# A change to a kernel

A Trainium2 kernel in Tile. Each change is traced through the code before it is run; then its result is given, and at the end why.

## The inputs

From the reference program:

~~~python
D_MODEL = 1024
BATCH = 1
SEQ = 2048
DEPTH = 2
N_A_LAYERS = DEPTH // 2
N_B_LAYERS = DEPTH - N_A_LAYERS
LRU_WIDTH = D_MODEL * 3 // 2
LRU_BLOCKS = 16
LRU_BLOCK_W = LRU_WIDTH // LRU_BLOCKS
CONV_WIDTH = 4
LRU_C = 8.0
N_Q_HEADS = 16
N_KV_HEADS = 2
GROUP = N_Q_HEADS // N_KV_HEADS
HEAD_DIM = 64
ATT_WIDTH = N_Q_HEADS * HEAD_DIM
WINDOW = 128
BLOCK = 128
EPS = 1e-6
kernel_name = "yoco_rglru_swa_sink_alibi_trunk"
_drawn_inputs = setup_inputs
def setup_inputs(seed: int = 0) -> dict:
    key = jax.random.key(seed)
    ks = jax.random.split(key, 20)
    nA, nB, R, D = N_A_LAYERS, N_B_LAYERS, LRU_WIDTH, D_MODEL
    f32 = jnp.float32
    nrm = lambda k, shape, s: jax.random.normal(k, shape, f32) * s
    x = jax.random.normal(ks[0], (BATCH, SEQ, D), f32)
    a_norm_g = 1.0 + nrm(ks[1], (nA, D), 0.02)
    a_w_in = nrm(ks[2], (nA, D, 2 * R), D ** -0.5)
    a_conv_w = nrm(ks[3], (nA, CONV_WIDTH, R), CONV_WIDTH ** -0.5)
    a_conv_b = nrm(ks[4], (nA, R), 0.01)
    a_gate_r_w = nrm(ks[5], (nA, LRU_BLOCKS, LRU_BLOCK_W, LRU_BLOCK_W), LRU_BLOCK_W ** -0.5)
    a_gate_r_b = nrm(ks[6], (nA, R), 0.01)
    a_gate_i_w = nrm(ks[7], (nA, LRU_BLOCKS, LRU_BLOCK_W, LRU_BLOCK_W), LRU_BLOCK_W ** -0.5)
    a_gate_i_b = nrm(ks[8], (nA, R), 0.01)
    a8 = jax.random.uniform(ks[9], (nA, R), f32, 0.9, 0.999)
    a0 = a8 ** (1.0 / LRU_C)
    a_lambda = jnp.log(a0) - jnp.log1p(-a0)
    a_w_out = nrm(ks[10], (nA, R, D), R ** -0.5)
    kv_norm_g = 1.0 + nrm(ks[11], (D,), 0.02)
    w_kv = nrm(ks[12], (D, 2 * N_KV_HEADS * HEAD_DIM), D ** -0.5)
    k_norm_g = 1.0 + nrm(ks[13], (HEAD_DIM,), 0.02)
    b_norm_g = 1.0 + nrm(ks[14], (nB, D), 0.02)
    b_w_in = nrm(ks[15], (nB, D, 2 * ATT_WIDTH), D ** -0.5)
    q_norm_g = 1.0 + nrm(ks[16], (nB, HEAD_DIM), 0.02)
    sinks = nrm(ks[17], (nB, N_Q_HEADS), 0.5)
    b_w_out = nrm(ks[18], (nB, ATT_WIDTH, D), ATT_WIDTH ** -0.5)
    return {"x": x, "a_norm_g": a_norm_g, "a_w_in": a_w_in, "a_conv_w": a_conv_w,
            "a_conv_b": a_conv_b, "a_gate_r_w": a_gate_r_w, "a_gate_r_b": a_gate_r_b,
            "a_gate_i_w": a_gate_i_w, "a_gate_i_b": a_gate_i_b, "a_lambda": a_lambda,
            "a_w_out": a_w_out, "kv_norm_g": kv_norm_g, "w_kv": w_kv, "k_norm_g": k_norm_g,
            "b_norm_g": b_norm_g, "b_w_in": b_w_in, "q_norm_g": q_norm_g, "sinks": sinks,
            "b_w_out": b_w_out}
def setup_inputs(seed=0):
    import zlib
    import numpy as np
    out = dict(_drawn_inputs(seed))
    spreads = {}
    factors = {'a_norm_g': 5.232,
     'a_gate_r_b': 8.0,
     'a_gate_i_b': 8.0,
     'kv_norm_g': 8.0,
     'k_norm_g': 8.0,
     'b_norm_g': 8.0,
     'q_norm_g': 8.0,
     'sinks': 64.0}
    for name, (base, spread) in spreads.items():
        noise = np.random.default_rng([zlib.crc32(name.encode()), seed]).standard_normal(out[name].shape)
        drawn = base * np.exp(spread * noise) if base else spread * noise
        out[name] = __import__('jax').numpy.asarray(drawn.astype(out[name].dtype))
    for name, factor in factors.items():
        out[name] = (out[name] * factor).astype(out[name].dtype)
    return out
~~~

## The kernel

This version passes the check below. Parts that the changes do not touch are left out, as marked.

~~~python
import itertools
import math
from contextlib import ExitStack
import numpy as np
import concourse.bass as bass
import concourse.tile as tile
from concourse import mybir
from concourse.masks import make_identity
from concourse._compat import with_exitstack
F32 = mybir.dt.float32
F16 = mybir.dt.float16
BF16 = mybir.dt.bfloat16
I32 = mybir.dt.int32
U32 = mybir.dt.uint32
AF = mybir.ActivationFunctionType
ALU = mybir.AluOpType
AX = mybir.AxisListType
P = 128
S = 2048
D = 1024
R = 1536
NB = S // P
KD = D // P
KR = R // P
CH = 512
NCH = S // CH
NTRI = 4
HEADS = 16
HD = 64
EPS = 1e-6
GCOLS = 576
NEG = -3.0e38
GAP_QK, GAP_SOFT, GAP_PT, NORM_AT, SPLIT_AT = 700.0, 8000.0, 9500.0, 0, 5
RATE = (3, 2, 2, 2)
LN2_15 = 15.0 * math.log(2.0)
DEBUG = ()
@with_exitstack
def trunk(ctx, tc, x, wA, gw, par, gains, woA, wkv, wB, woB, vec, alib, out, dbg=None):
    nc = tc.nc
    dbg = dbg or {}
    act, dve, pool, pe = nc.scalar, nc.vector, nc.gpsimd, nc.tensor
    cp = ctx.enter_context(tc.tile_pool(name="cp", bufs=1))
    wp = ctx.enter_context(tc.tile_pool(name="wp", bufs=1))
    xpool = ExitStack()
    xp = xpool.enter_context(tc.tile_pool(name="xn", bufs=1))
    tmp = [xp]
    dr = ctx.enter_context(tc.tile_pool(name="dr", bufs=1, space=bass.MemoryType.DRAM))
    psA = ExitStack()
    tpb = [2]
    psum = [psA.enter_context(tc.tile_pool(name="psA", bufs=1, space=bass.MemoryType.PSUM))]
    id16 = xp.tile([P, P], F16, name="id16")
    make_identity(nc, id16)
    id32 = xp.tile([P, P], F32, name="id32")
    make_identity(nc, id32)
    ones = cp.tile([P, P], F32, name="ones")
    dve.memset(ones, 1.0)
    mhalf = cp.tile([P, HEADS], F32, name="mhalf")
    dve.memset(mhalf, -0.5)
    gain = xp.tile([P, 3 * KD], F32, name="gain")
    nc.sync.dma_start(gain, gains)
    gabs = xp.tile([P, 3 * KD], F32, name="gabs")
    dve.scalar_tensor_tensor(gabs, gain, -1.0, gain, ALU.mult, ALU.max)
    pr = xp.tile([P, KR, 8], F32, name="pr")
    nc.sync.dma_start(pr, par.rearrange("p (t c) -> p t c", c=8))
    yD = dr.tile([NB, P, KR, P], F32, name="yD")
    x1D = dr.tile([NB, P, D], F32, name="x1D")
    def pst(shape, dt, tag, name, bufs):
        return psum[0].tile(shape, dt, tag=tag, name=name, bufs=bufs)
    cnt = [0]
    def uniq(s):
        cnt[0] += 1
        return f"{s}_{cnt[0]}"
    def floor2(mx, n, keep):
        tp = pst([n, P], F32, "tp", uniq("f2t"), 2)
        pe.transpose(tp, mx, id32)
        m1 = xp.tile([n, 1], F32, tag="f2m", name=uniq("f2m"), bufs=2)
        dve.tensor_reduce(m1, tp, AX.X, ALU.max)
        m2 = xp.tile([n, 1], F32, tag="f2n", name=uniq("f2n"), bufs=2)
        dve.tensor_scalar(m2, m1, 1e-30, None, ALU.max)
        m3 = xp.tile([n, 1], F32, tag="f2o", name=uniq("f2o"), bufs=2)
        dve.tensor_scalar(m3.bitcast(U32), m2.bitcast(U32), 0x7F800000, None, ALU.bitwise_and)
        dg = xp.tile([n, n], F32, tag="f2d", name=uniq("f2d"), bufs=2)
# ... lines 83 to 86 left out
    def col(name, n=1):
        return tmp[0].tile([P, n], F32, tag=f"{name}{n}", name=uniq(name), bufs=2)
    def mm(o, lhsT, rhs, start, stop):
        pe.matmul(o, lhsT, rhs, start=start, stop=stop, skip_group_check=True)
    cb2 = xp.tile([P, 2], F32, name="cb2")
    cneg = xp.tile([P, KR], F32, name="cneg")
    chalf = xp.tile([P, KR], F32, name="chalf")
    def conv_bounds():
        cabs = xp.tile([P, KR, 5], F32, name="cabs")
        dve.scalar_tensor_tensor(cabs, pr[:, :, 0:5], -1.0, pr[:, :, 0:5], ALU.mult, ALU.max)
        csum = xp.tile([P, KR], F32, name="csum")
        dve.tensor_reduce(csum, cabs[:, :, 0:4], AX.X, ALU.add)
        cmx = xp.tile([P, 2], F32, name="cmx")
        dve.tensor_reduce(cmx[:, 0:1], csum, AX.X, ALU.max)
        dve.tensor_reduce(cmx[:, 1:2], cabs[:, :, 4], AX.X, ALU.max)
        floor2(cmx, 2, cb2)
    def decay():
        nlam = xp.tile([P, KR], F32, name="nlam")
        lamv = pr[:, :, 7]
        dve.tensor_scalar(nlam, lamv, -1.0, None, ALU.mult)
        nal = xp.tile([P, KR], F32, name="nal")
        dve.tensor_tensor(nal, nlam, lamv, ALU.min)
        ee = xp.tile([P, KR], F32, name="ee")
        act.activation(ee, nal, AF.Exp)
        e2 = xp.tile([P, KR], F32, name="e2")
        dve.tensor_scalar(e2, ee, 2.0, None, ALU.add)
        e3 = xp.tile([P, KR], F32, name="e3")
        dve.reciprocal(e3, e2)
        sv = xp.tile([P, KR], F32, name="sv")
        dve.tensor_tensor(sv, ee, e3, ALU.mult)
        s2 = xp.tile([P, KR], F32, name="s2")
        dve.tensor_tensor(s2, sv, sv, ALU.mult)
        hn = xp.tile([P, KR], F32, name="hn")
        dve.tensor_scalar(hn, s2, 1.0 / 17.0, 1.0 / 15.0, ALU.mult, ALU.add)
        for d in (13, 11, 9, 7, 5, 3, 1):
            dve.tensor_tensor(hn, hn, s2, ALU.mult)
            dve.tensor_scalar(hn, hn, 1.0 / d, None, ALU.add)
        dve.tensor_tensor(hn, hn, sv, ALU.mult)
        sp = xp.tile([P, KR], F32, name="sp")
        dve.tensor_scalar(sp, nlam, 0.0, None, ALU.max)
        dve.scalar_tensor_tensor(sp, hn, 2.0, sp, ALU.mult, ALU.add)
        dve.tensor_scalar(cneg, sp, -8.0, None, ALU.mult)
        dve.tensor_scalar(chalf, sp, 4.0, None, ALU.mult)
    def wtile(name):
        return wp.tile([P, 2, 3072], F16, tag="W", name=name, bufs=4)
    def absmax_rows(src, nk, gcol, dest):
        a = col("amx", nk)
        dve.tensor_reduce(a, src, AX.X, ALU.max, apply_absolute_value=True)
        dve.tensor_tensor(a, a, gabs[:, gcol : gcol + nk], ALU.mult)
        dve.tensor_reduce(dest, a, AX.X, ALU.max)
    def row_scales(nk, gcol, inv):
        gs = col("gs", nk)
        dve.tensor_scalar(gs, gain[:, gcol : gcol + nk], inv, 16384.0, ALU.mult, ALU.mult)
        return gs
    def split_flat(src, scale, hi, lo):
        act.activation(hi, src, AF.Copy, scale=scale)
        dve.scalar_tensor_tensor(lo, src, scale, hi, ALU.mult, ALU.subtract)
    def rstd10(ss):
        var = col("var")
        dve.tensor_scalar(var, ss, 1.0 / D, EPS, ALU.mult, ALU.add)
        rs = col("rs")
        pool.tensor_tensor(rs, var, mhalf[:, 0:1], ALU.pow)
        r10 = col("r10")
        dve.tensor_scalar(r10, rs, 1024.0, None, ALU.mult)
        return r10
    def normalize(xb, hi, lo):
        ss = col("ss")
        act.activation(lo.bitcast(BF16), xb, AF.Square, accum_out=ss)
        split_flat(xb, rstd10(ss), hi, lo)
    def transpose_to(parts, dest):
        for w in range(2):
            tp = pst([P, KD, P], F16, "tp", uniq("xt"), tpb[0])
            for k in range(KD):
                pe.transpose(tp[:, k], parts[w][:, k * P : (k + 1) * P], id16)
            if w == 0:
                act.copy(dest[:, w], tp)
            else:
                dve.tensor_copy(dest[:, w], tp)
    def flip(src, dest):
        nc.sync.dma_start_transpose(dest, src)
    def run_side(side, n):
        for _ in range(n):
            if next(side, None) is None:
                return
    def drain(g):
        for _ in g or ():
            pass
    PASSES = ((0, 0), (0, 1), (1, 0))
    p1pool = ExitStack()
    p1 = p1pool.enter_context(tc.tile_pool(name="p1", bufs=1, side="right"))
    ymx = xp.tile([P, NCH, KR], F32, name="ymx")
    xnT = [xp.tile([P, 2 * KD * CH], F16, name=f"xnT{c}") for c in range(NCH)]
    xnV = [t.rearrange("p (w k n) -> p w k n", w=2, k=KD) for t in xnT]
    uhist = xp.tile([P, KR, 3], F32, name="uhist")
    hlast = xp.tile([P, KR], F32, name="hlast")
    def stx(name, shape, dt=F32):
        return p1.tile(shape, dt, tag="st", name=uniq(name), bufs=3)
    def load_x(c, b, dst):
        nc.sync.dma_start(dst, x[c * CH + b * P : c * CH + (b + 1) * P, :])
    def turn_x(c, b, parts):
        transpose_to(parts, xnV[c][:, :, :, b * P : (b + 1) * P])
    def xparts(i):
        if i % 2 == 0:
            t = p1.tile([P, 2, D], F16, tag="xhl", name=uniq("xhl"), bufs=1)
            return t[:, 0], t[:, 1]
        return tuple(p1.tile([P, D], F16, tag=f"ri{w}", name=uniq("xri"), bufs=4) for w in range(2))
    def norm_chunk(c):
        for b in range(CH // P):
            xb = stx("xb", [P, D])
            load_x(c, b, xb)
            yield 1
            t = p1.tile([P, 2, D], F16, tag="xhl", name=uniq("xhl"), bufs=1)
            normalize(xb, t[:, 0], t[:, 1])
            flip(t.rearrange("p w d -> p (w d)"), xnV[c].rearrange("p w k n -> p (w k) n")[:, :, b * P : (b + 1) * P])
            yield 1
    def prep_part(g, part, W):
        st = []
        for h in range(2):
            t = stx("st", [P, 4, 384])
            c0 = part * R + g * 384
            nc.sync.dma_start(
                t, wA[:, c0 : c0 + 384].rearrange("(k p) c -> p k c", p=P)[:, 4 * h : 4 * h + 4]
            )
            st.append(t)
        yield 1
        mx = col("mx", 2)
        for h in range(2):
            absmax_rows(st[h], 4, 4 * h, mx[:, h : h + 1])
            yield 1
        m = col("m")
        dve.tensor_reduce(m, mx, AX.X, ALU.max)
        pw = col("pw%d" % part)
        floor2(m, 1, pw)
        inv = col("inv")
        dve.reciprocal(inv, pw)
        gs = row_scales(KD, 0, inv)
        w = wtile(uniq("w")).rearrange("p a (k c) -> p a k c", k=KD)
        W["w%d" % part], W["p%d" % part] = w, pw
        for k in range(KD):
            split_flat(st[k // 4][:, k % 4], gs[:, k : k + 1], w[:, 0, k], w[:, 1, k])
            if k % 2:
                yield 1
    def prep_gates(g, W):
        st = stx("gst", [P, 2 * GCOLS])
        nc.sync.dma_start(st, gw[g])
        yield 1
        m = col("m")
        dve.tensor_reduce(m, st, AX.X, ALU.max, apply_absolute_value=True)
        yield 1
        pw = col("pwg")
        floor2(m, 1, pw)
        inv = col("inv")
        dve.reciprocal(inv, pw)
        sc = col("gsc")
        dve.tensor_scalar(sc, inv, 16384.0, None, ALU.mult)
        w = p1.tile([P, 2, 2, GCOLS], F16, tag="gw", name=uniq("gw"), bufs=2)
        for i in range(2):
            split_flat(st[:, i * GCOLS : (i + 1) * GCOLS], sc, w[:, 0, i], w[:, 1, i])
            yield 1
        W["gt"], W["pg"] = w, pw
    def scales_x(g, W):
        px = W["p0"]
        b1 = col("b1")
        dve.tensor_scalar(b1, px, cb2[:, 0:1], 4096.0, ALU.mult, ALU.mult)
        b2 = col("b2")
        dve.scalar_tensor_tensor(b2, cb2[:, 1:2], 2.0, b1, ALU.mult, ALU.add)
        pb = col("pb")
        dve.tensor_scalar(pb.bitcast(U32), b2.bitcast(U32), 0x7F800000, None, ALU.bitwise_and)
        ipb = col("ipb")
        dve.reciprocal(ipb, pb)
        cws = col("cws")
        dve.tensor_scalar(cws, ipb, px, 1.0 / 1024.0, ALU.mult, ALU.mult)
        cbs = col("cbs")
        dve.tensor_scalar(cbs, ipb, 16384.0, None, ALU.mult)
        cw = xp.tile([P, 3, 5], F32, tag="cwS", name=uniq("cwS"), bufs=2)
        dve.tensor_scalar(cw[:, :, 0:4], pr[:, 3 * g : 3 * g + 3, 0:4], cws, None, ALU.mult)
        dve.tensor_scalar(cw[:, :, 4:5], pr[:, 3 * g : 3 * g + 3, 4:5], cbs, None, ALU.mult)
        isig = col("isig")
        dve.tensor_scalar(isig, pb, 2.0**-14, None, ALU.mult)
        W["cw"], W["isig"], W["pb"] = cw, isig, pb
    def scales_g(W):
        rsc = col("rsc")
        dve.tensor_scalar(rsc, W["pb"], W["pg"], 2.0**-28, ALU.mult, ALU.mult)
        gsc = col("gsc2")
        dve.tensor_scalar(gsc, W["p1"], 2.0**-24, None, ALU.mult)
        W["rsc"], W["gsc"] = rsc, gsc
    def prep(g, W):
        yield from prep_part(g, 0, W)
        scales_x(g, W)
        yield from prep_part(g, 1, W)
        yield from prep_gates(g, W)
        scales_g(W)
    def proj(w, j, c, name):
        o = pst([P, CH], F32, "mm", name, 6)
        n = 0
        for wi, xi in PASSES:
            for k in range(KD):
                mm(o, w[:, wi, k, j * P : (j + 1) * P], xnV[c][:, xi, k, :], n == 0, n == 3 * KD - 1)
                n += 1
        return o
    def unit(g, c, W, last=False):
        xs, hls, gss = [], [], []
        def inx(j):
            t = 3 * g + j
            o = proj(W["w0"], j, c, uniq("pu"))
            u = p1.tile([P, CH + 3], F32, tag="u", name=uniq("u"), bufs=3)
            act.copy(u[:, 3:], o)
            if c == 0:
                pool.memset(u[:, 0:3], 0.0)
            else:
                pool.tensor_copy(u[:, 0:3], uhist[:, t])
            if c + 1 < NCH:
                pool.tensor_copy(uhist[:, t], u[:, CH : CH + 3])
            xc = p1.tile([P, CH], F32, tag="xc", name=uniq("xc"), bufs=4)
            cw = W["cw"]
            dve.tensor_scalar(xc, u[:, 0:CH], cw[:, j, 0:1], cw[:, j, 4:5], ALU.mult, ALU.add)
            for d in range(1, 4):
                dve.scalar_tensor_tensor(xc, u[:, d : d + CH], cw[:, j, d : d + 1], xc, ALU.mult, ALU.add)
            hl = p1.tile([P, 2, CH], F16, tag="hl", name=uniq("hl"), bufs=4)
            act.copy(hl[:, 0], xc)
            dve.tensor_tensor(hl[:, 1], xc, hl[:, 0], ALU.subtract)
            xs.append(xc)
            hls.append(hl)
        def ing(j):
            o = proj(W["w1"], j, c, uniq("pg"))
            gs = p1.tile([P, CH], F32, tag="gs", name=uniq("gs"), bufs=4)
            act.activation(gs, o, AF.Sigmoid, scale=W["gsc"])
            dve.scalar_tensor_tensor(gs, o, W["gsc"], gs, ALU.mult, ALU.mult)
            gss.append(gs)
        def gate(w):
            gt = W["gt"]
            o = [pst([P, CH], F32, "mm", uniq("pr"), 6) for _ in range(3)]
            for j in range(3):
                for n, (wi, xi) in enumerate(PASSES):
                    mm(o[j], gt[:, wi, w, j * P : (j + 1) * P], hls[j][:, xi], n == 0, False)
            for n, (wi, xi) in enumerate(PASSES):
                mm(o[0][96:128], gt[:, wi, w, 384:416], hls[1][:, xi], False, n == 2)
                mm(o[1][0:64], gt[:, wi, w, 416:480], hls[0][:, xi], False, n == 2)
            for n, (wi, xi) in enumerate(PASSES):
                mm(o[1][64:128], gt[:, wi, w, 480:544], hls[2][:, xi], False, n == 2)
                mm(o[2][0:32], gt[:, wi, w, 544:576], hls[1][:, xi], False, n == 2)
            row = []
            for j in range(3):
                t = 3 * g + j
                v = p1.tile([P, CH], F32, tag=f"ri{w}", name=uniq("ri"), bufs=4)
                act.activation(v, o[j], AF.Sigmoid, bias=pr[:, t, 5 + w : 6 + w], scale=W["rsc"])
                row.append(v)
            return row
        def decayed(ra):
            qs = []
            for j in range(3):
                t = 3 * g + j
                q = p1.tile([P, CH], F32, tag="q", name=uniq("q"), bufs=3)
                act.activation(q, ra[j], AF.Tanh, scale=chalf[:, t : t + 1])
                qs.append(q)
            for j in range(3):
                t = 3 * g + j
                act.activation(ra[j], ra[j], AF.Exp, scale=cneg[:, t : t + 1])
            for j in range(3):
                act.activation(qs[j], qs[j], AF.Sqrt)
            return qs
        def recur(j, a, i, q):
            t = 3 * g + j
            dve.scalar_tensor_tensor(i, xs[j], W["isig"], i, ALU.mult, ALU.mult)
            dve.scalar_tensor_tensor(q, a, 1.0, q, ALU.add, ALU.mult)
            dve.tensor_tensor(i, i, q, ALU.mult)
            h = p1.tile([P, CH], F32, tag="h", name=uniq("h"), bufs=2)
            init = 0.0 if c == 0 else hlast[:, t : t + 1]
            dve.tensor_tensor_scan(h, a, i, init, ALU.mult, ALU.add)
            if c + 1 < NCH:
                pool.tensor_copy(hlast[:, t : t + 1], h[:, CH - 1 : CH])
            return h
        def emit_y(j, h):
            t = 3 * g + j
            gs = gss[j]
            dve.tensor_tensor(gs, h, gs, ALU.mult)
            dve.tensor_reduce(ymx[:, c, t : t + 1], gs, AX.X, ALU.max, apply_absolute_value=True)
            pool.dma_start(
                yD[4 * c : 4 * c + 4, :, t, :].rearrange("b p n -> p b n"),
                gs.rearrange("p (b n) -> p b n", n=P),
            )
        for j in range(3):
            inx(j)
            yield 1
        if not last:
            for j in range(3):
                ing(j)
# ... lines 374 to 377 left out
            for j in range(3):
                emit_y(j, recur(j, r[j], i[j], q[j]))
        else:
            ing(0)
            yield 1
# ... lines 383 to 392 left out
    part0 = prep_part(0, 0, W0)
    xs2 = [wtile(f"xs{i}").rearrange("p a c -> p (a c)").bitcast(F32) for i in range(2)]
    xb0 = [xs2[b // 3][:, (b % 3) * D : (b % 3 + 1) * D] for b in range(6)]
    load_x(0, 0, xb0[0])
    load_x(0, 1, xb0[1])
    next(part0)
    load_x(0, 2, xb0[2])
    load_x(0, 3, xb0[3])
    parts = {}
    for b in range(4):
        parts[b] = xparts(b)
        normalize(xb0[b], *parts[b])
        if b > 0:
            turn_x(0, b - 1, parts[b - 1])
        if b < 2:
            next(part0)
        if b == 1:
            next(part0)
    turn_x(0, 3, parts[3])
    drain(part0)
    conv_bounds()
    scales_x(0, W0)
    def first_side():
        yield from prep_part(0, 1, W0)
        yield from prep_gates(0, W0)
        decay()
        scales_g(W0)
    def side0():
        for c in range(1, NCH):
            yield from norm_chunk(c)
            yield "chunk"
    def w_out_scale():
        omx = xp.tile([P, KR], F32, name="omx")
        for k in range(KR):
            st = stx("wst", [P, D])
            nc.sync.dma_start(st, woA[k * P : (k + 1) * P, :])
            yield 1
            dve.tensor_reduce(omx[:, k : k + 1], st, AX.X, ALU.max, apply_absolute_value=True)
        om = col("m")
        dve.tensor_reduce(om, omx, AX.X, ALU.max)
        yield 1
        floor2(om, 1, pwo)
        iwo = xp.tile([P, 1], F32, name="iwo")
        dve.reciprocal(iwo, pwo)
        dve.tensor_scalar(swo, iwo, 16384.0, None, ALU.mult)
    wo = []
    def w_out_prep(q):
        w = wtile(uniq("wo")).rearrange("p a (k c) -> p a k c", k=3)
        wo.append(w)
        for k in range(3):
            st = stx("wst", [P, D])
            nc.sync.dma_start(st, woA[(3 * q + k) * P : (3 * q + k + 1) * P, :])
            yield 1
            split_flat(st, swo, w[:, 0, k], w[:, 1, k])
    def y_scale(c):
        ym = col("m")
        dve.tensor_reduce(ym, ymx[:, c], AX.X, ALU.max)
        floor2(ym, 1, py[c])
        iy = col("iy")
        dve.reciprocal(iy, py[c])
        dve.tensor_scalar(sy[c], iy, 16384.0, None, ALU.mult)
        dve.tensor_scalar(cA[c], py[c], pwo, 2.0**-28, ALU.mult, ALU.mult)
    pwo = xp.tile([P, 1], F32, name="pwo")
    swo = xp.tile([P, 1], F32, name="swo")
    py, sy, cA = ([xp.tile([P, 1], F32, name=f"{n}{c}") for c in range(NCH)] for n in ("py", "sy", "cA"))
    W = W0
    for g in range(NTRI):
        Wn = {}
        if g == 0:
            side = itertools.chain(first_side(), side0())
        elif g + 1 < NTRI:
            side = prep(g + 1, Wn)
        else:
            side = itertools.chain(w_out_scale(), w_out_prep(0), w_out_prep(1))
        for c in range(NCH):
            last = g == NTRI - 1 and c == NCH - 1
            if last:
                drain(side)
                side = w_out_prep(2)
            if g == 0 and c == NCH - 1:
                side = prep(1, Wn)
            for _ in unit(g, c, W, last):
                run_side(side, RATE[g] if not (g == 0 and c == 0) else 5)
            if g == 0 and c + 1 < NCH:
                while next(side, "chunk") != "chunk":
                    pass
            if g == NTRI - 1 and not last and c > 0:
                y_scale(c - 1)
        drain(side)
        W = Wn
    y_scale(NCH - 2)
    drain(w_out_prep(3))
    y_scale(NCH - 1)
    p1pool.close()
    bw = ctx.enter_context(tc.tile_pool(name="bw", bufs=1, side="right", reuse_waits="tile"))
    wq = [bw.tile([P, 2, 2, 2 * D], F16, name=f"wq{i}") for i in range(4)]
    wk = bw.tile([P, 2, KD, 256], F16, name="wk")
    vecs = bw.tile([P, 144], F32, name="vecs")
    xT = [bw.tile([P, 2 * KD, P], F16, name=f"xT{i}") for i in range(2)]
    nc.sync.dma_start(vecs, vec)
    pB = {k: bw.tile([P, 1], F32, name=f"pw_{k}") for k in ("kv", "q", "g", "o")}
    swb = bw.tile([P, 1], F32, name="swb")
    def out_block(b):
        c = b // 4
        base = xnT[b % 3].bitcast(F32)
        yb = base[:, 0 : KR * P]
        nc.sync.dma_start(yb, yD[b].rearrange("p t n -> p (t n)"))
        xb = base[:, KR * P : KR * P + D]
        nc.sync.dma_start(xb, x[b * P : (b + 1) * P, :])
        h0 = 2 * (KR * P + D)
        yh = [xnT[b % 3][:, h0 + i * KR * P : h0 + (i + 1) * KR * P] for i in range(2)]
        split_flat(yb, sy[c], *yh)
        o = [pst([P, CH], F32, "mm", uniq("po"), 6) for _ in range(2)]
        for lo, hi in ((0, 9), (9, KR)):
            for n in range(2):
                i = 0
                for t in range(lo, hi):
                    for yi, wi in PASSES:
                        mm(
                            o[n],
                            yh[yi][:, t * P : (t + 1) * P],
                            wo[t // 3][:, wi, t % 3, n * CH : (n + 1) * CH],
                            t == 0 and yi == 0 and wi == 0,
                            t == KR - 1 and wi == 1,
                        )
                yield 1
        for n in range(2):
            xs_ = xb[:, n * CH : (n + 1) * CH]
            dve.scalar_tensor_tensor(xs_, o[n], cA[c], xs_, ALU.mult, ALU.add)
        pool.dma_start(x1D[b], xb)
    stg = [0]
    def bstage(n):
        stg[0] += 1
        return xnT[3].bitcast(F32)[:, (stg[0] % 2) * 2048 : (stg[0] % 2) * 2048 + n]
    def prep_rows(load, pieces, nk, gcol, key):
        mx = col("bmx", pieces)
# ... lines 529 to 547 left out
    def load_kv(i):
        st = bstage(KD * 256).rearrange("p (k c) -> p k c", k=KD)
        nc.sync.dma_start(st, wkv.rearrange("(k p) c -> p k c", p=P))
        return st, wk[:, 0], wk[:, 1]
    def load_wB(half):
        def f(i):
            st = bstage(2 * D).rearrange("p (k c) -> p k c", k=2)
            nc.sync.dma_start(
                st, wB[2 * i * P : (2 * i + 2) * P, half * D : (half + 1) * D].rearrange("(k p) c -> p k c", p=P)
            )
            v = wq[i][:, :, :, half * D : (half + 1) * D]
            return st, v[:, 0], v[:, 1]
        return f
    def w_outB_scale():
        omb = col("omb", 4)
        for i in range(4):
            st = bstage(2 * D)
            nc.sync.dma_start(
                st.rearrange("p (k c) -> p k c", k=2),
                woB[2 * i * P : (2 * i + 2) * P, :].rearrange("(k p) c -> p k c", p=P),
            )
            yield 1
            dve.tensor_reduce(omb[:, i : i + 1], st, AX.X, ALU.max, apply_absolute_value=True)
        m = col("m")
        dve.tensor_reduce(m, omb, AX.X, ALU.max)
        yield 1
        floor2(m, 1, pB["o"])
        iwb = col("inv")
        dve.reciprocal(iwb, pB["o"])
        dve.tensor_scalar(swb, iwb, 16384.0, None, ALU.mult)
    side = itertools.chain(
        prep_rows(load_kv, 1, KD, KD, "kv"),
        prep_rows(load_wB(0), 4, 2, 2 * KD, "q"),
        prep_rows(load_wB(1), 4, 2, 2 * KD, "g"),
        w_outB_scale(),
    )
    for b in range(NB):
        for _ in out_block(b):
            run_side(side, 2 if b else 0)
        if b == NB - 3:
            drain(side)
            fx = xnT[3].bitcast(F32)[:, 0:D]
            nc.sync.dma_start(fx, x1D[0])
            fh = xnT[3][:, 2 * D : 4 * D]
            normalize(fx, fh[:, 0:D], fh[:, D : 2 * D])
            flip(fh, xT[0])
    xpool.close()
    psA.close()
    psum[0] = ctx.enter_context(tc.tile_pool(name="psB", bufs=1, space=bass.MemoryType.PSUM, reuse_waits="tile"))
    p3 = ctx.enter_context(tc.tile_pool(name="p3", bufs=1, reuse_waits="tile"))
    tmp[0] = p3
    wob = [wtile(uniq("wob")).rearrange("p a b -> p (a b)") for _ in range(3)]
    yhl = wob[2][:, 4 * D : 6 * D]
    ppx = wtile("ppx").rearrange("p a b -> p (a b)")
    xhl = ppx[:, 0 : 2 * D]
    pT = ppx[:, 2 * D : 4 * D].rearrange("p (w h n) -> p w h n", w=2, h=8)
    pU = ppx[:, 4 * D : 6 * D].rearrange("p (w h n) -> p w h n", w=2, h=8)
    def orow(wi, k):
        i = 3 * wi + k % 3 if k < 6 else 2 * wi + k - 6
        return wob[k // 3][:, i * D : (i + 1) * D]
    def prep_out(k):
        stw = p3.tile([P, D], F32, tag="f4", name=uniq("wst"), bufs=2)
        nc.sync.dma_start(stw, woB[k * P : (k + 1) * P, :])
        split_flat(stw, swb, orow(0, k), orow(1, k))
    gg = p3.tile([P, HD], F32, name="gg")
    dve.scalar_tensor_tensor(gg, vecs[:, 0:64], 0.125, vecs[:, 64:128], ALU.mult, ALU.mult)
    ggm = p3.tile([P, 1], F32, name="ggm")
    dve.tensor_reduce(ggm, gg, AX.X, ALU.max, apply_absolute_value=True)
    dve.tensor_scalar(ggm, ggm, 2.0**-20, None, ALU.max)
    pgg = p3.tile([P, 1], F32, name="pgg")
    dve.tensor_scalar(pgg.bitcast(U32), ggm.bitcast(U32), 0x7F800000, None, ALU.bitwise_and)
    igg = p3.tile([P, 1], F32, name="igg")
    dve.reciprocal(igg, pgg)
    gk = p3.tile([P, HD], F32, name="gk")
    dve.tensor_scalar(gk, gg, igg, 2048.0, ALU.mult, ALU.mult)
    qsc = p3.tile([P, HEADS], F32, name="qsc")
    ssc = p3.tile([P, HEADS], F32, name="ssc")
# ... lines 625 to 628 left out
    iss = p3.tile([P, 1], F32, name="iss")
    dve.tensor_scalar(iss, igg, 2.0**15, None, ALU.mult)
    al = p3.tile([P, 2 * P], F32, name="al")
    nc.sync.dma_start(al, alib)
    dve.tensor_scalar(al, al, iss, None, ALU.mult)
    negt = p3.tile([P, P], F32, name="negt")
    pool.affine_select(negt, ones, [[1, P]], ALU.is_gt, 0.0, base=0, channel_multiplier=-1)
    mask = p3.tile([P, P], I32, name="mask")
    dve.tensor_copy(mask, negt)
    dve.tensor_scalar(negt, negt, NEG, None, ALU.mult)
    def eps_of(key, name):
        i = p3.tile([P, 1], F32, name=name + "i")
        dve.reciprocal(i, pB[key])
        e = p3.tile([P, 1], F32, name=name)
        dve.tensor_scalar(i, i, 2.0**24, None, ALU.mult)
        dve.tensor_tensor(e, i, i, ALU.mult)
        dve.tensor_scalar(e, e, EPS, None, ALU.mult)
        return e
    epsk = eps_of("kv", "epsk")
    epsq = eps_of("q", "epsq")
    gscB = p3.tile([P, 1], F32, name="gscB")
    dve.tensor_scalar(gscB, pB["g"], 2.0**-24, None, ALU.mult)
    cB = p3.tile([P, 1], F32, name="cB")
    dve.tensor_scalar(cB, pB["o"], pB["kv"], 2.0**-31, ALU.mult, ALU.mult)
    st = [dict() for _ in range(NB)]
    def proj3(o, xt, w, n0, n1):
        i = 0
        for xi, wi in PASSES:
            for k in range(KD):
                mm(o, xt[:, xi * KD + k, :], w(wi, k)[:, n0:n1], i == 0, i == 3 * KD - 1)
                i += 1
                if i % 4 == 0:
                    yield 4 * (n1 - n0) / 2.4
    def qrow(wi, k):
        return wq[k // 2][:, wi, k % 2, :]
    def kvrow(wi, k):
        return wk[:, wi, k, :]
    def fetch(b):
        xb = p3.tile([P, D], F32, tag="x1", name=uniq("x1"), bufs=4)
        nc.sync.dma_start(xb, x1D[b])
        st[b]["x1"] = xb
    def norm(b):
        normalize(st[b]["x1"], xhl[:, 0:D], xhl[:, D : 2 * D])
        flip(xhl, xT[b % 2])
    def project(b):
        d = st[b]
        xt = xT[b % 2]
        kv = pst([P, 256], F32, "mm", uniq("pkv"), 3)
        yield from proj3(kv, xt, kvrow, 0, 256)
        kn = p3.tile([P, 2, HD], F32, tag="kn", name=uniq("kn"), bufs=1)
        kss = col("kss", 2)
# ... lines 680 to 685 left out
        kd = p3.tile([P, 2, 2, 2, HD], F16, tag="kd", name=uniq("kd"), bufs=1)
# ... lines 687 to 692 left out
        kt = p3.tile([P, 2, 2, 2, P], F16, tag="kT", name=uniq("kT"), bufs=2)
        flip(
            kd.rearrange("p h w r d -> p (h w r d)"), kt.rearrange("p h w r n -> p (h w) r n")[:, :, 1, :]
        )
        if b == 0:
            pool.memset(kt[:, :, :, 0, :], 0.0)
        else:
            pool.tensor_copy(kt[:, :, :, 0, :], st[b - 1]["kT"][:, :, :, 1, :])
        d["kT"] = kt
        v32 = p3.tile([P, 2, HD], F32, tag="v32", name=uniq("v32"), bufs=2)
        act.activation(v32, kv[:, 128:256].rearrange("p (h d) -> p h d", h=2), AF.Copy, scale=2.0**-21)
        vt = p3.tile([P, 2, 2, 2, HD], F16, tag="vt", name=uniq("vt"), bufs=2)
        act.copy(vt[:, 0, :, 0], v32)
        pool.tensor_tensor(vt[:, 0, :, 1], v32, vt[:, 0, :, 0], ALU.subtract)
        vd = p3.tile([P, 2, HD], F32, tag="vd", name=uniq("vd"), bufs=1)
        if b == 0:
            pool.tensor_scalar(vd, v32, -1.0, None, ALU.mult)
        else:
            pool.tensor_tensor(vd, st[b - 1]["v32"], v32, ALU.subtract)
        act.copy(vt[:, 1, :, 0], vd)
        pool.tensor_tensor(vt[:, 1, :, 1], vd, vt[:, 1, :, 0], ALU.subtract)
        d["v32"], d["vt"] = v32, vt
        qn = p3.tile([P, HEADS, HD], F32, tag="f4", name=uniq("qn"), bufs=2)
        qh = p3.tile([P, HEADS, 2, HD], F16, tag="qh", name=uniq("qh"), bufs=1)
        sq = qh.rearrange("p h r d -> p (h r d)").bitcast(F32)
        qss = col("qss", HEADS)
        for n in range(2):
            o = pst([P, CH], F32, "mm", uniq("pq"), 3)
            yield from proj3(o, xt, qrow, n * CH, n * CH + CH)
            sl = qn[:, 8 * n : 8 * n + 8].rearrange("p h d -> p (h d)")
            act.activation(sq[:, n * CH : n * CH + CH], o, AF.Square)
# ... lines 724 to 733 left out
    def split_q(b):
        d = st[b]
        qn, qh = d["qn"], d["qh"]
        act.copy(qh[:, :, 0], qn)
        dve.tensor_tensor(qh[:, :, 1], qn, qh[:, :, 0], ALU.subtract)
        qT = p3.tile([P, HEADS, P], F16, tag="qT", name=uniq("qT"), bufs=1)
        flip(qh.rearrange("p h r d -> p (h r d)"), qT)
        d["qT"] = qT
    def project_gate(b):
        d = st[b]
        xt = xT[b % 2]
        gs = p3.tile([P, D], F32, tag="gs", name=uniq("gs"), bufs=2)
        for n in range(2):
            o = pst([P, CH], F32, "mm", uniq("pg"), 3)
            yield from proj3(o, xt, qrow, D + n * CH, D + n * CH + CH)
            sl = gs[:, n * CH : n * CH + CH]
            act.activation(sl, o, AF.Sigmoid, scale=gscB)
            dve.scalar_tensor_tensor(sl, o, gscB, sl, ALU.mult, ALU.mult)
        d["gs"] = gs
    def attend(b):
        d = st[b]
        qT, kt, vt = d["qT"], d["kT"], d["vt"]
        s = p3.tile([P, HEADS, P], F32, tag="s", name=uniq("s"), bufs=1)
# ... lines 757 to 762 left out
        def soft(n):
            hs = slice(8 * n, 8 * n + 8)
            dve.tensor_tensor(mt[:, hs], mr[:, hs], ssc[:, hs], ALU.mult)
            dve.tensor_tensor(mt[:, hs], mt[:, hs], vecs[:, 128 + 8 * n : 136 + 8 * n], ALU.max)
            dve.tensor_scalar(bi[:, hs], mt[:, hs], -1.0, LN2_15, ALU.mult, ALU.add)
            for h in range(8 * n, 8 * n + 8):
                dve.tensor_scalar(s[:, h], s[:, h], ssc[:, h : h + 1], bi[:, h : h + 1], ALU.mult, ALU.add)
            act.activation(s[:, hs], s[:, hs], AF.Exp)
            dve.tensor_tensor(sk[:, hs], vecs[:, 128 + 8 * n : 136 + 8 * n], bi[:, hs], ALU.add)
            act.activation(sk[:, hs], sk[:, hs], AF.Exp)
        def norms(n):
            hs = slice(8 * n, 8 * n + 8)
            dve.tensor_reduce(lsum[:, hs], s[:, hs], AX.X, ALU.add)
            dve.tensor_tensor(lsum[:, hs], lsum[:, hs], sk[:, hs], ALU.add)
            dve.reciprocal(rl[:, hs], lsum[:, hs])
        def scale_gate(n):
            hs = slice(8 * n, 8 * n + 8)
            gv = d["gs"].rearrange("p (h d) -> p h d", d=HD)
            pool.tensor_tensor(gv[:, hs], gv[:, hs], rl[:, hs].unsqueeze(2).to_broadcast([P, 8, HD]), ALU.mult)
        def cut(n):
            hs = slice(8 * n, 8 * n + 8)
            ph = p3.tile([P, 2, 8, P], F16, tag="ph", name=uniq("ph"), bufs=2)
            dve.tensor_copy(ph[:, 0], s[:, hs])
            dve.tensor_tensor(ph[:, 1], s[:, hs], ph[:, 0], ALU.subtract)
            return ph
        def turn(n, ph):
            flip(ph.rearrange("p w h n -> p (w h n)"), pT.rearrange("p w h n -> p (w h) n"))
            for w in range(2):
                pool.affine_select(
                    pU[:, w], pT[:, w], [[0, 8], [-1, P]], ALU.is_gt, 0.0, base=0, channel_multiplier=1
                )
        def weigh(n, y):
            for q4 in range(2):
                o = pst([P, 4, 2, HD], F32, "po", uniq("po"), 2)
                for i in range(4):
                    h = 4 * q4 + i
                    of = o[:, i].rearrange("p a d -> p (a d)")
                    mm(of, pT[:, 0, h], vt[:, 0, n].rearrange("p a d -> p (a d)"), True, False)
                    mm(of, pU[:, 0, h], vt[:, 1, n].rearrange("p a d -> p (a d)"), False, False)
                    mm(o[:, i, 0], pT[:, 1, h], vt[:, 0, n, 0], False, False)
                    mm(o[:, i, 0], pU[:, 1, h], vt[:, 1, n, 0], False, True)
                c0 = n * CH + q4 * 256
                yv = y[:, c0 : c0 + 256].rearrange("p (h d) -> p h d", d=HD)
                act.copy(yv, o[:, :, 1])
                dve.tensor_tensor(yv, yv, o[:, :, 0], ALU.add)
                if q4 == 0:
                    yield 800
        for hp in range(8):
            o = pst([P, 2, 2 * P], F32, "s", uniq("s"), 3)
            for i in range(2):
                h = 2 * hp + i
                for w in range(2):
                    mm(o[:, i], qT[:, h], kt[:, h // 8, w].rearrange("p r n -> p (r n)"), w == 0, w == 1)
            sl = s[:, 2 * hp : 2 * hp + 2]
            act.copy(sl, o[:, :, P:])
# ... lines 818 to 835 left out
        y = p3.tile([P, D], F32, tag="f4", name=uniq("y"), bufs=2)
        yield from weigh(0, y)
        turn(1, c1)
        scale_gate(1)
        yield GAP_PT
        yield from weigh(1, y)
        dve.tensor_tensor(y, y, d["gs"], ALU.mult)
        ya = col("ya")
# ... lines 844 to 855 left out
        yT = p3.tile([P, 2 * KD, P], F16, tag="yT", name=uniq("yT"), bufs=1)
        flip(yhl, yT)
        d["yT"] = yT
    def finish(b):
        d = st[b]
        yT = d["yT"]
        for n in range(2):
            o = pst([P, CH], F32, "mm", uniq("pf"), 3)
            yield from proj3(o, yT, orow, n * CH, n * CH + CH)
            sl = d["x1"][:, n * CH : n * CH + CH]
            dve.scalar_tensor_tensor(sl, o, d["co"], sl, ALU.mult, ALU.add)
        pool.dma_start(out[b * P : (b + 1) * P, :], d["x1"])
    def between(b):
        if b + 3 < NB:
            fetch(b + 3)
        if 0 < b and b + 1 < NB:
            yield from project(b + 1)
        if b > 0:
            if b == NB - 1:
                yield from project_gate(b)
            for i, t in enumerate(finish(b - 1)):
                if i == SPLIT_AT and b + 1 < NB:
                    split_q(b + 1)
                yield t
        if b + 2 < NB:
            for i, t in enumerate(project_gate(b + 1)):
                if i == NORM_AT:
                    norm(b + 2)
                if b == 0 and i == SPLIT_AT:
                    split_q(1)
                yield t
                if b == 0 and i < KD:
                    prep_out(i)
    def weave(main, fill):
        debt = 0.0
        for gap in main:
            debt += gap
            while fill is not None and debt > 0:
                t = next(fill, None)
                if t is None:
                    fill = None
                else:
                    debt -= t
        drain(fill)
    fetch(0)
    fetch(1)
    fetch(2)
    norm(1)
    drain(project(0))
    for i, t in enumerate(project_gate(0)):
        if i == SPLIT_AT:
            split_q(0)
    drain(project(1))
    for b in range(NB):
        weave(attend(b), between(b))
    drain(finish(NB - 1))
_OUTS = [((S, D), "float32")]
def _layout(inputs):
    f = lambda n: np.ascontiguousarray(np.asarray(inputs[n]), dtype=np.float32)
    wr, wi = f("a_gate_r_w")[0], f("a_gate_i_w")[0]
    gw = np.zeros((NTRI, P, 2, GCOLS), np.float32)
    for g in range(NTRI):
        for i, w in enumerate((wr, wi)):
            b = w[4 * g : 4 * g + 4]
            o = gw[g, :, i]
            o[0:96, 0:96] = b[0]
            o[96:128, 96:128] = b[1][0:32, 0:32]
            o[0:64, 128:192] = b[1][32:96, 32:96]
            o[64:128, 192:256] = b[2][0:64, 0:64]
            o[0:32, 256:288] = b[2][64:96, 64:96]
            o[32:128, 288:384] = b[3]
            o[0:64, 384:416] = b[1][32:96, 0:32]
            o[96:128, 416:480] = b[1][0:32, 32:96]
            o[0:32, 480:544] = b[2][64:96, 0:64]
            o[64:128, 544:576] = b[2][0:64, 64:96]
    par = np.zeros((P, KR, 8), np.float32)
    par[:, :, 0:4] = f("a_conv_w")[0].reshape(4, KR, P).transpose(2, 1, 0)
    for c, n in ((4, "a_conv_b"), (5, "a_gate_r_b"), (6, "a_gate_i_b"), (7, "a_lambda")):
        par[:, :, c] = f(n)[0].reshape(KR, P).T
    gains = np.concatenate(
        [g.reshape(KD, P).T for g in (f("a_norm_g")[0], f("kv_norm_g"), f("b_norm_g")[0])], axis=1
    )
    vec = np.broadcast_to(
        np.concatenate([f("q_norm_g")[0], f("k_norm_g"), f("sinks")[0]])[None, :], (P, 144)
    )
    slopes = np.exp2(-8.0 * np.arange(1, HEADS + 1, dtype=np.float32) / HEADS).astype(np.float32)
    q, j = np.arange(P)[:, None], np.arange(P)[None, :]
    dist = np.where(j <= q, q - j, q - j + P).astype(np.float32)
    alib = -slopes[None, :2, None] * dist[:, None, :]
    return {
        "x": f("x")[0],
        "wA": f("a_w_in")[0],
        "gw": gw.reshape(NTRI, P, 2 * GCOLS),
        "par": par.reshape(P, KR * 8),
        "gains": gains,
        "woA": f("a_w_out")[0],
        "wkv": f("w_kv"),
        "wB": f("b_w_in")[0],
        "woB": f("b_w_out")[0],
        "vec": vec,
        "alib": alib.reshape(P, 2 * P).astype(np.float32),
    }
def kernel(**inputs):
    import concourse.bacc as _bacc
    from concourse.bass_utils import run_bass_kernel_spmd as _run
    nc = _bacc.Bacc("TRN2", target_bir_lowering=False, num_devices=1)
    arrays, args = {}, []
    for name, a in _layout(inputs).items():
        a = np.ascontiguousarray(a)
        arrays[f"in_{name}_dram"] = a
        args.append(
            nc.dram_tensor(f"in_{name}_dram", a.shape, mybir.dt.from_np(a.dtype), kind="ExternalInput").ap()
        )
    for i, (shape, dtype) in enumerate(_OUTS):
        dt = mybir.dt.from_np(np.dtype(dtype))
        args.append(nc.dram_tensor(f"out_{i}_dram", shape, dt, kind="ExternalOutput").ap())
    with tile.TileContext(nc) as tc:
        trunk(tc, *args)
    r = _run(nc, [arrays], core_ids=[0])
    return r.results[0]["out_0_dram"].reshape(1, S, D)
~~~

## The check

Each version is built for the chip and then run in the instruction-level simulator with its race detector on. The run must end, and the outputs must be finite and agree with the reference within bounds. A version can fail by a data race, a semaphore race, a deadlock, NaN or inf, wrong values, a read of memory that it has not written, or a refusal by the build. The simulator fills memory that was never written with NaN and refuses most reads of bytes that still belong to an earlier tile. Tile gives a tile its slot at its first write; tiles of one tag take their slots in the order in which the code first writes them, while other ready work may be reordered; a deadlock over slots is found when the kernel is built. The race detector takes semaphore waits and drains, with what follows from them, as order. Queue order serves between TensorE's matmuls and transposes, except in the row-tile case below; on another engine it does not order a compute instruction's write after an earlier compute instruction's read, whatever the distance. It also counts as data races, when nothing orders them, two engines on one PSUM bank and 32-partition quadrant, reads included; two matmuls from different row tiles of one tiling mode into one bank and quadrant; and two Pool instructions in which different Q7 cores both read or both write the same 16 partitions, the cores being counted from each operand's start partition. A wait on an engine's compute instruction covers its earlier compute instructions. Most reads of SBUF or PSUM bytes last written under another tensor's name are refused, padding included.

## Change 1, to the kernel above

~~~diff
--- before.py
+++ after.py
@@ -28,7 +28,7 @@
 HEADS = 16
 HD = 64
 EPS = 1e-6
-GCOLS = 576
+GCOLS = 448
 NEG = -3.0e38
 GAP_QK, GAP_SOFT, GAP_PT, NORM_AT, SPLIT_AT = 700.0, 8000.0, 9500.0, 0, 5
 RATE = (3, 2, 2, 2)
@@ -320,11 +320,12 @@
                 for n, (wi, xi) in enumerate(PASSES):
                     mm(o[j], gt[:, wi, w, j * P : (j + 1) * P], hls[j][:, xi], n == 0, False)
             for n, (wi, xi) in enumerate(PASSES):
-                mm(o[0][96:128], gt[:, wi, w, 384:416], hls[1][:, xi], False, n == 2)
-                mm(o[1][0:64], gt[:, wi, w, 416:480], hls[0][:, xi], False, n == 2)
-            for n, (wi, xi) in enumerate(PASSES):
-                mm(o[1][64:128], gt[:, wi, w, 480:544], hls[2][:, xi], False, n == 2)
-                mm(o[2][0:32], gt[:, wi, w, 544:576], hls[1][:, xi], False, n == 2)
+                for i in range(3):
+                    ri = slice(32 * i, 32 * i + 32)
+                    for d in range(2):
+                        j = (i + 1 + d) % 3
+                        c0 = 384 + 32 * d
+                        mm(o[j][32 * j : 32 * j + 32], gt[ri, wi, w, c0 : c0 + 32], hls[i][ri, xi], False, n == 2)
             row = []
             for j in range(3):
                 t = 3 * g + j
@@ -918,20 +919,25 @@
         for i, w in enumerate((wr, wi)):
             b = w[4 * g : 4 * g + 4]
             o = gw[g, :, i]
-            o[0:96, 0:96] = b[0]
-            o[96:128, 96:128] = b[1][0:32, 0:32]
-            o[0:64, 128:192] = b[1][32:96, 32:96]
-            o[64:128, 192:256] = b[2][0:64, 0:64]
-            o[0:32, 256:288] = b[2][64:96, 64:96]
-            o[32:128, 288:384] = b[3]
-            o[0:64, 384:416] = b[1][32:96, 0:32]
-            o[96:128, 416:480] = b[1][0:32, 32:96]
-            o[0:32, 480:544] = b[2][64:96, 0:64]
-            o[64:128, 544:576] = b[2][0:64, 64:96]
+            for j in range(3):
+                m = [r for r in range(P) if r // 32 != j]
+                o[np.ix_(m, [j * P + r for r in m])] = b[j]
+                r = slice(32 * j, 32 * j + 32)
+                o[r, j * P + 32 * j : j * P + 32 * j + 32] = b[3][r, r]
+                for d in range(2):
+                    k = (j + 1 + d) % 3
+                    o[r, 384 + 32 * d : 416 + 32 * d] = b[3][r, 32 * k : 32 * k + 32]
+    perm = []
+    for g in range(NTRI):
+        for j in range(3):
+            m = iter(range(96 * (4 * g + j), 96 * (4 * g + j + 1)))
+            for r in range(P):
+                perm.append(96 * (4 * g + 3) + r if r // 32 == j else next(m))
+    perm = np.array(perm)
     par = np.zeros((P, KR, 8), np.float32)
-    par[:, :, 0:4] = f("a_conv_w")[0].reshape(4, KR, P).transpose(2, 1, 0)
+    par[:, :, 0:4] = f("a_conv_w")[0][:, perm].reshape(4, KR, P).transpose(2, 1, 0)
     for c, n in ((4, "a_conv_b"), (5, "a_gate_r_b"), (6, "a_gate_i_b"), (7, "a_lambda")):
-        par[:, :, c] = f(n)[0].reshape(KR, P).T
+        par[:, :, c] = f(n)[0].reshape(R)[perm].reshape(KR, P).T
     gains = np.concatenate(
         [g.reshape(KD, P).T for g in (f("a_norm_g")[0], f("kv_norm_g"), f("b_norm_g")[0])], axis=1
     )
@@ -944,11 +950,11 @@
     alib = -slopes[None, :2, None] * dist[:, None, :]
     return {
         "x": f("x")[0],
-        "wA": f("a_w_in")[0],
+        "wA": f("a_w_in")[0][:, np.concatenate([perm, R + perm])],
         "gw": gw.reshape(NTRI, P, 2 * GCOLS),
         "par": par.reshape(P, KR * 8),
         "gains": gains,
-        "woA": f("a_w_out")[0],
+        "woA": f("a_w_out")[0][perm],
         "wkv": f("w_kv"),
         "wB": f("b_w_in")[0],
         "woB": f("b_w_out")[0],
~~~

### Trace

1. The hunks, in order.
- `GCOLS` goes from 576 to 448. This shrinks the `gst` staging tile (tag "st"), the `gw` weight tile `[P, 2, 2, GCOLS]` and the DRAM array `gw`.
- In `gate`, four cross-tile matmuls per pass with full 128-row operands become six matmuls per pass. Each has 32-row operands `gt[ri, ...]`, `hls[i][ri, xi]` and a 32-partition output `o[j][32j:32j+32]`, in the three PSUM tiles of tag "mm".
- `_layout` packs `gw` anew and builds `perm`. `par` is permuted by `perm`.
- The columns of `wA` (both halves) and the rows of `woA` are permuted by `perm`.

2. Is `perm` a permutation of the 1536 channels? For group g and tile j, rows with `r // 32 == j` take `96 * (4 * g + 3) + r`, with r in 32j..32j+31. Over j = 0, 1, 2 that covers offsets 0..95 of block 4g+3 once each. The other 96 rows draw `next(m)` from block 4g+j, exactly 96 values. For g = 0: tile 0 holds channels 288..319, then 0..95. Tile 1 holds 96..127, 320..351, 128..191. Tile 2 holds 192..255, 352..383, 256..287. For g = 3 the largest value is 96·15 + 95 = 1535. Each group stays within its own 384 channels, so the list is a bijection of length 1536.

3. Do all channel-indexed inputs follow it? The conv weights, `a_conv_b`, both gate biases and `a_lambda` go through `[perm]`. `wA` takes `np.concatenate([perm, R + perm])`, which matches `c0 = part * R + g * 384` in `prep_part`. `woA` takes `[perm]` on rows, and `out_block` contracts `yh` tile t with `wo[t // 3][:, wi, t % 3]`, rows `(3 * q + k) * P` onward. The conv and the scan work per channel, and `gains` is indexed by D. The channel order is consistent end to end.

4. Is the packed `gw` right? `o[np.ix_(m, [j * P + r for r in m])] = b[j]` puts the 96×96 block on the rows and columns of tile j that hold block 4g+j, in the ascending order that `next(m)` used. The diagonal piece `b[3][r, r]` sits at rows 32j.., columns `j * P + 32 * j`. The cross pieces `b[3][r, 32k:32k+32]` sit at rows of j, column 384 + 32d, with k = (j+1+d) % 3. The kernel reads `gt[ri, wi, w, c0 : c0 + 32]` with `j = (i + 1 + d) % 3`, the same map from input third i to output third j. The top column is 416 + 32 = 448 = `GCOLS`. `prep_gates` writes all 448 columns of `w[:, 0, i]` and `w[:, 1, i]` through `split_flat`, and `inx` writes all 128 partitions of `hl`, so every new read has a writer under its own name. The arithmetic matches the reference blocks.

5. Space. `gst` falls from 1152 to 896 fp32 per partition, below the 1536 of `[P, 4, 384]` that sizes tag "st". `gw` shrinks from 4608 to 3584 bytes per slot. The PSUM tiles are unchanged: each `[P, 512]` fp32 tile is one 2 KiB bank, and three are live.

6. Operand legality. `lhsT` and `rhs` both start at partition 32i in {0, 32, 64}, and the output starts at 32j in {0, 32, 64}. The Trainium skill, "TensorE: Matmul & The Clock Gate", says the row tile comes from the start partition of the SBUF operands and the column tile from the output's start partition, at 0/32/64/96. All new starts are in that set. K = 32, M = 32 and N = 512 are within limits. Each new matmul therefore runs as a 32×32 tile at position (32i, 32j).

7. Accumulation bits. The first loop opens each `o[j]` with `n == 0` over 128 partitions and 512 columns, and sets every bit in the bank. The new matmuls all pass `start` False and add. `n == 2` now marks two matmuls per output region as last, and `last_mm` acts like no flag on the chip. The bits give the right sums if the writes land one after another.

8. The new loop by hand, pass n = 0:
- i=0, d=0: j=1, rows 0..31, into `o[1][32:64]`.
- i=0, d=1: j=2, rows 0..31, into `o[2][64:96]`.
- i=1, d=0: j=2, rows 32..63, into `o[2][64:96]`.
- i=1, d=1: j=0, rows 32..63, into `o[0][0:32]`.
- i=2, d=0: j=0, rows 64..95, into `o[0][0:32]`.
- i=2, d=1: j=1, rows 64..95, into `o[1][32:64]`.

Pass n = 1 opens with i=0, d=0 into `o[1][32:64]` again, directly behind the row-64 write there. Pass n = 2 repeats the pattern and ends on i=2, d=1.

9. Do two row tiles write one bank and quadrant? The second and third matmuls of step 8 both write quadrant 2 of the bank of `o[2]`, one from row tile 0 and one from row tile 32, both in the 32×32 mode, back to back. The fourth and fifth do the same on quadrant 0 of `o[0]` from row tiles 32 and 64. The sixth and the first of the next pass do it on quadrant 1 of `o[1]` from row tiles 64 and 0. The Trainium skill, "PSUM — Partial Sum Buffer", states that different row tiles may not access one bank at the same time, that software must synchronize them, and that such a pair raises the collision error at four or more columns. Here there are 512.

10. Does anything order these pairs? The loop body holds only the `mm` call. No instruction of another engine stands between the two matmuls as a dependency, since the readers `act.activation(v, o[j], AF.Sigmoid, ...)` come after all 18. Tile gives two TensorE instructions on one tile queue order only, and the check accepts queue order between TensorE instructions except across row tiles. Side work from `run_side` enters only at the yields of `unit`, and `gate` has no yield. The removed matmuls used `gt[:, ...]` and `hls[..][:, xi]` from partition 0 with 128 rows, so they had one row tile and queue order sufficed. The change brings in the one case that queue order does not cover, and each output region needs both of its two row tiles, so no reordering of the queue separates them by a wait.

11. Remaining places. The step from the 128×128 matmuls of the first loop to the first 32×32 matmul crosses tiling modes, which the stated rule on row tiles of one mode does not name; it adds nothing to the ranking. The calls of `gate` in `unit` lie in lines left out; the printed lines consume `r[j], i[j], q[j]`, and `gate` is the printed producer of those gate rows. Pool tags and slot counts are the same as before, so the slot order is unaltered.

12. Weighing. The permutation, the packing, the shapes and the operand starts check out in steps 2 to 7, so neither a refusal nor an unwritten read nor a layout error comes first. The fault of steps 9 and 10 holds on every schedule and is met in the first `gate` call, g = 0, c = 0, pass n = 0, at the pair into `o[2][64:96]` from rows 0..31 and rows 32..63. The forecast is a data race: two matmuls from different row tiles into one PSUM bank and quadrant with only queue order between them.

Verdict before the run: it fails with a data race (chance of passing: 9 in 100).

### Result

The version failed with a data race.

~~~text
PsumBankConflict: PSUM bank conflict (core 0): PE WRITE(pr_160_765) and the earlier PE WRITE(pr_160_765) both use PSUM bank 6, partitions 64-95, and nothing orders them: the earlier instruction is PE instruction #446 and engine PE is only synchronized with PE instructions through #320. PSUM collision: two Tensor Engine matmuls from different row tiles (stationary operands at SBUF partitions 0 and 32, tiling mode 32x32) write the same PSUM bank quadrant (partitions 64-95 and 64-95) without ordering. The PE array runs different row tiles of one tiling mode concurrently; on trn2 this is NRT error 1004 (PSUM_COLLISION) at 4 or more fp32 columns per matmul and silently wrong sums at 1-2 columns.
Prior Instruction I-776 :  PE Matmult out=[dt.float32@pr_160_765_set+32768:[[512, 32], [1, 512]]] in=[dt.float16@hl_64_371_set:[[1024, 32], [1, 512]], dt.float16@gw_96_483_set+416:[[1792, 32], [1, 32]]] start_tensor_calc=False stop_tensor_calc=False tile_size=(32, 32) tile_position=(0, 64) ldweights=False 
Current Instruction I-777 :  PE Matmult out=[dt.float32@pr_160_765_set+32768:[[512, 32], [1, 512]]] in=[dt.float16@hl_84_450_set+32768:[[1024, 32], [1, 512]], dt.float16@gw_96_483_set+57728:[[1792, 32], [1, 32]]] start_tensor_calc=False stop_tensor_calc=False tile_size=(32, 32) tile_position=(32, 64) ldweights=False 
~~~

## Trying a fix

Steps 9 and 10 found this: instructions I-776 and I-777 are the pair into `o[2][64:96]`, tile positions (0, 64) and (32, 64), bank 6. Every output third needs a cross-engine wait between its two row tiles; a DVE read between the `d` halves supplies it.

~~~diff
--- before.py
+++ after.py
@@ -320,11 +320,16 @@
                 for n, (wi, xi) in enumerate(PASSES):
                     mm(o[j], gt[:, wi, w, j * P : (j + 1) * P], hls[j][:, xi], n == 0, False)
-            for n, (wi, xi) in enumerate(PASSES):
-                for i in range(3):
-                    ri = slice(32 * i, 32 * i + 32)
-                    for d in range(2):
+            seen = col("seen")
+            for d in range(2):
+                c0 = 384 + 32 * d
+                for n, (wi, xi) in enumerate(PASSES):
+                    for i in range(3):
+                        ri = slice(32 * i, 32 * i + 32)
                         j = (i + 1 + d) % 3
-                        c0 = 384 + 32 * d
                         mm(o[j][32 * j : 32 * j + 32], gt[ri, wi, w, c0 : c0 + 32], hls[i][ri, xi], False, n == 2)
+                if d == 0:
+                    for j in range(3):
+                        rj = slice(32 * j, 32 * j + 32)
+                        dve.tensor_copy(seen[rj], o[j][rj, 0:1])
             row = []
             for j in range(3):
~~~

For fixed `d`, each output third has one row tile. The DVE read waits for the three `d == 0` writes, and the `d == 1` writes wait for that read, so all pairs gain order. Sums and bits are unchanged. `seen` adds two tiny slots, against 2048 bytes saved in `gw`. Remaining risks are a refusal of the mid-group read and a later fault that this one hid; both look small. Chance of passing: 83 in 100.

The patched version passed the check.

The run confirms that the wait cures the race and that the mid-group PSUM read is accepted (not run on a chip). "Every output third needs a cross-engine wait" is too strong: operands from one row tile would also do. "Sums and bits are unchanged" holds for the products added and the written-bits, but the patch moves `d` outside `n`, so the fp32 additions come in another order and may round differently. The patch keeps `GCOLS = 448` and the permutation, but makes the second `d` half wait for the first and adds three reads per gate whose values nothing uses. No other printed place needs mending.

## Why change 1 failed

The deciding rule is in the Trainium skill, "PSUM — Partial Sum Buffer": different row tiles may not write one bank at once, and software must synchronize them. Before the change, every cross matmul read all 128 rows from partition 0, a single row tile, so queue order was enough. The fault is real on a chip too: that page reports error 1004 from four fp32 columns up, and these matmuls write 512 (chip not run).

The trace in hindsight. Steps 8 to 10 decided it, and they hold. The failing result settles step 6, since the build accepted the 32×32 tiles. It also shows that the mode change of step 11 was not reported ahead of this pair. Step 12's "g = 0, c = 0" is likely, but the message does not name it, and the calls of `gate` stand in left-out lines, as step 11 said. The patched version keeps `perm` and the cross packing and its outputs agreed with the reference, which supports steps 2 to 4 and the sums of step 7. It showed no second fault, and the mode change passed as well.

To carry over. When a change slices matmul operands so that they lie in different row tiles, list the tiling mode, row tile, PSUM bank and output quadrant of each matmul. Two matmuls of one tiling mode from different row tiles that write one bank and quadrant need a wait or an explicit drain between them, because TensorE queue order does not cover them. Operands from a single row tile, or a separate bank for each row tile, avoid the case.
